# A change to a kernel

A Trainium2 kernel in raw Bass. Each change is traced through the code before it is run; then its result is given, and at the end why.

## The inputs

From the reference program:

~~~python
D_MODEL = 1024
BATCH = 1
SEQ = 512
DEPTH = 2
D_MIX = 2 * D_MODEL
D_CONV = D_MIX // 2
CONV_GROUPS = 16
SHORT_CONV = 3
D_SSM = D_MIX - D_CONV
SSM_HEADDIM = 64
SSM_HEADS = D_SSM // SSM_HEADDIM
SSM_GROUPS = 2
SSM_STATE = 128
SSM_CONV = 4
SSM_CHUNK = 128
D_XBC = D_SSM + 2 * SSM_GROUPS * SSM_STATE
D_IN = 3 * D_CONV + D_SSM + D_XBC + SSM_HEADS
SPLITS = [D_CONV, 2 * D_CONV, 3 * D_CONV, 3 * D_CONV + D_SSM, 3 * D_CONV + D_SSM + D_XBC]
PEER_HEADS = 8
PEER_KEYS = 128
PEER_EXPERTS = PEER_KEYS * PEER_KEYS
PEER_TOPK = 16
PEER_DHALF = 128
PEER_BLOCK = 128
PLE_DIM = 256
EPS = 1e-6
kernel_name = "hymba_conv_ssd_peer_trunk"
_drawn_inputs = setup_inputs
def setup_inputs(seed: int = 0) -> dict:
    key = jax.random.key(seed)
    ks = jax.random.split(key, 24)
    f32 = jnp.float32
    nrm = lambda k, shape, scale: (jax.random.normal(k, shape, f32) * scale).astype(f32)
    gain = lambda k, shape: 1.0 + 0.05 * jax.random.normal(k, shape, f32)
    dt0 = jnp.exp(jax.random.uniform(ks[7], (DEPTH, SSM_HEADS), f32) * (jnp.log(0.1) - jnp.log(0.001)) + jnp.log(0.001))
    return {
        "x": nrm(ks[0], (BATCH, SEQ, D_MODEL), 1.0),
        "p": nrm(ks[1], (DEPTH, BATCH, SEQ, PLE_DIM), 1.0),
        "norm_mix_w": gain(ks[2], (DEPTH, D_MODEL)),
        "w_in": nrm(ks[3], (DEPTH, D_MODEL, D_IN), D_MODEL ** -0.5),
        "conv_w": nrm(ks[4], (DEPTH, SHORT_CONV, D_CONV), SHORT_CONV ** -0.5),
        "mconv_w": nrm(ks[5], (DEPTH, SSM_CONV, D_XBC), SSM_CONV ** -0.5),
        "mconv_b": nrm(ks[6], (DEPTH, D_XBC), 0.01),
        "dt_bias": dt0 + jnp.log(-jnp.expm1(-dt0)),
        "a_log": jnp.log(jax.random.uniform(ks[8], (DEPTH, SSM_HEADS), f32, 1.0, 16.0)),
        "d_skip": gain(ks[9], (DEPTH, SSM_HEADS)),
        "conv_norm_w": gain(ks[10], (DEPTH, D_CONV)),
        "ssd_norm_w": gain(ks[11], (DEPTH, D_SSM)),
        "w_out": nrm(ks[12], (DEPTH, D_MIX, D_MODEL), D_MIX ** -0.5),
        "norm_ffn_w": gain(ks[13], (DEPTH, D_MODEL)),
        "peer_wq": nrm(ks[14], (DEPTH, D_MODEL, PEER_HEADS * 2 * PEER_DHALF), D_MODEL ** -0.5),
        "peer_keys": nrm(ks[15], (DEPTH, PEER_HEADS, 2, PEER_KEYS, PEER_DHALF), PEER_DHALF ** -0.5),
        "peer_u": nrm(ks[16], (DEPTH, PEER_EXPERTS, D_MODEL), D_MODEL ** -0.5),
        "peer_v": nrm(ks[17], (DEPTH, PEER_EXPERTS, D_MODEL), PEER_HEADS ** -0.5),
        "norm_ple_w": gain(ks[18], (DEPTH, D_MODEL)),
        "w_ple_gate": nrm(ks[19], (DEPTH, D_MODEL, D_MODEL), D_MODEL ** -0.5),
        "w_ple": nrm(ks[20], (DEPTH, PLE_DIM, D_MODEL), PLE_DIM ** -0.5),
        "final_norm_w": gain(ks[21], (D_MODEL,)),
    }
def setup_inputs(seed=0):
    import zlib
    import numpy as np
    out = dict(_drawn_inputs(seed))
    spreads = {}
    factors = {'mconv_b': 2.74, 'norm_ple_w': 4.253}
    for name, (base, spread) in spreads.items():
        noise = np.random.default_rng([zlib.crc32(name.encode()), seed]).standard_normal(out[name].shape)
        drawn = base * np.exp(spread * noise) if base else spread * noise
        out[name] = __import__('jax').numpy.asarray(drawn.astype(out[name].dtype))
    for name, factor in factors.items():
        out[name] = (out[name] * factor).astype(out[name].dtype)
    return out
~~~

## The kernel

This version passes the check below. Parts that the changes do not touch are left out, as marked.

~~~python
from contextlib import ExitStack
import concourse.bass as bass
from concourse import mybir
F32 = mybir.dt.float32
I32 = mybir.dt.int32
U32 = mybir.dt.uint32
ALU = mybir.AluOpType
ACT = mybir.ActivationFunctionType
AX = mybir.AxisListType
P = 128
EPS = 1e-6
NEG = -3.0e38
GELU_C = 0.7978845608028654
GELU_A = 0.044715
TOP_STAGES = 12
VEC_PER_ROUND = 399
SCA_PER_ROUND = 8
class Signal:
    def __init__(self, sem, per_turn, early=None, head=0):
        self.sem, self.per_turn, self.head = sem, per_turn, head
        self.early = per_turn if early is None else early
    def at(self, turn, n):
        if isinstance(turn, int):
            return min(turn, 2) * self.early + max(turn - 2, 0) * self.per_turn + n + self.head
        return turn * self.per_turn + (2 * self.early - 2 * self.per_turn + n + self.head)
class Steps:
    def __init__(self, per_round):
        self.n, self.per_round = 0, per_round
    def one(self):
        self.n += 1
        return 1
    def so_far(self, turn):
        if isinstance(turn, int):
            return self.n
        return turn * self.per_round + (self.n - 2 * self.per_round)
def expert_rows():
    out, slot = [], 0
    count = {"u": 0, "vector": 0, "tensor": 0}
    def row(kind, b, k):
        nonlocal slot
        who = "u" if kind == "u" else ("vector" if (k % 4 == 3 if b == 0 else k % 2 == 1) else "tensor")
        count[who] += 1
        out.append((who, b, k, slot, count[who]))
        slot += 1
    lead = 12
    for k in range(P):
        row("u", 0, k)
    out.append(("w1", 0, 0, 0, 0))
    for k in range(2):
        row("u", 1, k)
    out.append(("w2", 0, 0, 0, 0))
    for k in range(2, lead):
        row("u", 1, k)
    for k in range(lead, P):
        row("u", 1, k)
        row("v", 0, k - lead)
    out.append(("w1", 1, 0, 0, 0))
    for k in range(P - lead, P - lead + 2):
        row("v", 0, k)
    out.append(("w2", 1, 0, 0, 0))
    for k in range(P - lead + 2, P):
        row("v", 0, k)
    out.append(("add", 0, 0, 0, 0))
    for k in range(P):
        row("v", 1, k)
    out.append(("add", 1, 0, 0, 0))
    return out, count
def schedule(entries, stages):
    total = sum(w for _, w in stages)
    upto, done = {}, 0.0
    for name, w in stages:
        done += w
        upto[name] = round(entries * done / total)
    return upto
def over(ap, axis, n):
    a = ap.unsqueeze(axis)
    shape = list(a.shape)
    shape[axis] = n
    return a.to_broadcast(shape)
def trunk(nc, x, p, norm_mix_w, w_in, conv_w, mconv_w, mconv_b, dt_bias, a_log, d_skip, conv_norm_w,
          ssd_norm_w, w_out, norm_ffn_w, peer_wq, peer_keys, peer_u, peer_v, norm_ple_w, w_ple_gate,
          w_ple, final_norm_w, out):
    D = x.shape[2]
    SEQ = x.shape[1]
    DEPTH = p.shape[0]
    KT = D // P
    NBLK = SEQ // P
    HB = 2
    HALVES = NBLK // HB
    T = HB * P
    D_IN = w_in.shape[2]
    HEADS = dt_bias.shape[1]
    HD = D // HEADS
    HG = HEADS // 2
    CONV_K, MCONV_K = conv_w.shape[1], mconv_w.shape[1]
    XT = mconv_b.shape[1] // P
    PH, KEYS, EXPERTS = peer_keys.shape[1], peer_keys.shape[3], peer_u.shape[1]
    TOPK = 16
    J = 2 * PH
    assert SEQ == 2 * T and DEPTH == 2
    SLOTS = PH * TOPK
    PLE = p.shape[3]
    PT = PLE // P
    NW = 512
    TPU = NW // P
    IN_COLS = [D, D + NW, 2 * D, 2 * D + NW, 0, NW, 3 * D, 3 * D + NW] + [4 * D + NW * i for i in range(XT // TPU)]
    U_IN = 0
    U_OUT = len(IN_COLS)
    U_Q = U_OUT + 4
    U_PLE = U_Q + 4
    UNITS = U_PLE + 4
    EVEN = U_PLE - U_PLE // 2
    ODD = U_PLE // 2
    R_CONV = 0
    R_MCONV = R_CONV + CONV_K * KT
    R_MB = R_MCONV + MCONV_K * XT
    R_CN = R_MB + XT
    R_SN = R_CN + KT
    ROWS = R_SN + KT
    SMALL = 16 * 9
    RING = 8
    SUMS = 448
    BODY = 2 * RING
    entries, n_rows = expert_rows()
    tensor_rows = [sum(e[0] == "tensor" and e[1] <= b for e in entries) for b in range(HB)]
    vector_rows = [sum(e[0] == "vector" and e[1] <= b for e in entries) for b in range(HB)]
    diag_groups = [(0, 4 * q, 1, 3) for q in range(P // 4)] + [(1, 8 * q, 2, 4) for q in range(P // 8)]
    group_of, group_end, at = {}, [], 0
# ... lines 129 to 133 left out
    embed_stages = [("e_norm.a", 5), ("e_norm.b", 5), ("e_norm.c", 4), ("e0.0", 7), ("e0.1", 7), ("e1", 4), ("e2.0", 7), ("e2.1", 7), ("e3", 4), ("e4", 6)]
    mix_stages = [("norm0.a", 5), ("norm0.b", 5), ("norm0.c", 4), ("dt", 3)] + [(f"in{u}.{m}", 3.6) for u in range(U_OUT) for m in range(TPU)]
    mix_stages += [("cum0", 4), ("cum1", 4)] + [(f"ssd{i}{x}", w) for i in range(4) for x, w in (("a", 6), ("b", 6), ("c", 5))]
    mix_stages += [("post0", 4), ("post1", 4)] + [(f"out{i}.{b}", 7) for i in range(4) for b in range(HB)]
    mix_stages += [("norm1.a", 5), ("norm1.b", 5), ("norm1.c", 4)] + [(f"q{i}.{m}", 3.6) for i in range(4) for m in range(TPU)] + [("keys", 5), ("score", 5)]
    mix_stages += [(f"top{b}.{j}", 5) for b in range(HB) for j in range(TOP_STAGES)] + [("end", 1)]
    UPTO = {"mix": schedule(len(entries), mix_stages), "both": schedule(len(entries), embed_stages + mix_stages),
            "embed": schedule(len(entries), embed_stages + [("end", 300)])}
    with ExitStack() as c:
        def sb(name, shape, dt=F32):
            return c.enter_context(nc.sbuf_tensor(name, shape, dt))
        def ps(name, shape):
            return c.enter_context(nc.psum_tensor(name, shape, F32))
        def sem(name):
            return c.enter_context(nc.semaphore(name))
# ... lines 149 to 151 left out
        xf = sb("xf", [P, HB, D])
# ... lines 153 to 159 left out
        etmp = sb("etmp", [P, TPU, T])
        state = sb("state", [P, HEADS, HD])
        ring = sb("ring", [P, RING, D])
        junk = sb("junk", [P, 2, D])
        CONV_IN = KT * (CONV_K - 1 + T)
        XBC_IN = XT * (MCONV_K - 1 + T)
        arena = sb("arena", [P, 12 * D + CONV_IN + XBC_IN])
        def region(k0, shape):
            n = 1
            for s in shape:
                n *= s
            flat = arena[:, k0 * D:k0 * D + n]
            if len(shape) == 1:
                return flat
            names = "abc"[:len(shape)]
            sizes = {names[i]: shape[i] for i in range(1, len(shape))}
            return flat.rearrange(f"p ({' '.join(names)}) -> p {' '.join(names)}", **sizes)
# ... lines 177 to 188 left out
        xfn = region(12, [HB, D])
# ... lines 190 to 205 left out
        fin = sb("fin", [P, 2, NBLK])
# ... lines 207 to 228 left out
        idx_u = sb("idx_u", [P, HB, SLOTS], I32)
        gsum = sb("gsum", [P, PH])
        gate = sb("gate", [P, HB, SLOTS])
        act = sb("act", [P, HB, SLOTS])
        gl = sb("gl", [P, HB, SLOTS])
        idx_c = sb("idx_c", [P, HB, SLOTS], I32)
        gate_c = sb("gate_c", [P, HB, SLOTS])
# ... lines 236 to 303 left out
        tv_exp = Signal(sem("s_gate_exp"), 2)
        eidx_done = Signal(sem("s_eidx"), 2)
        idx_done = Signal(sem("s_idx"), 2)
        s_row = [sem(f"s_row{r}") for r in range(RING)]
        ROWS_PER_TURN = 2 * T // RING
        handed = Signal(sem("s_handed"), 1)
        used = {"u": Signal(sem("s_u_used"), n_rows["u"]), "vector": Signal(sem("s_v_added"), n_rows["vector"]),
                "tensor": Signal(sem("s_v_multiplied"), n_rows["tensor"])}
        gelu_raw = Signal(sem("s_gelu_raw"), 2)
        gelu_exp = Signal(sem("s_gelu_exp"), 2)
        w_done = Signal(sem("s_weights"), 2)
        diag_done = Signal(sem("s_diag"), len(diag_groups))
        added = Signal(sem("s_block_added"), 2)
        held = sem("s_held")
# ... lines 318 to 321 left out
        turn_end = sem("s_turn_end")
# ... lines 323 to 325 left out
        s_finsq = sem("s_final_sumsq")
        s_out = sem("s_out")
        def turn_barrier(eng, turn):
            eng.drain()
            eng.sem_inc(turn_end, 1)
            eng.wait_ge(turn_end, (turn + 1) * 5)
            eng.sem_inc(held, 1)
        x_v = x.rearrange("o (b p) d -> p (o b) d", p=P)
        out_v = out.rearrange("o (b p) d -> p (o b) d", p=P)
# ... lines 335 to 350 left out
        def _(sp):
            def stream(src, par, turn, pos):
                if pos >= 2:
                    sp.wait_ge(proj.sem, proj.at(turn, pos - 1))
                    sp.sem_inc(held, 1)
                sp.dma_start(wbuf[:, par, 0:src.shape[1], :], src).then_inc(w_in_sem[par].sem, 16)
            def load_gain(row):
                sp.dma_start(gain[:, :], row.to_broadcast([P, D])).then_inc(gains.sem, 16)
            def embed(turn, half, layer, pos0):
                load_gain(norm_ple_w[layer:layer + 1, :])
                sp.dma_start(ptok[:, :, :], p_v[:, bass.ds(half * HB + layer * NBLK, HB), :]).then_inc(p_in.sem, 16)
                for i in range(4):
                    n, g = divmod(i, 2)
                    view, kt = ((wg_v, KT), (wp_v, PT))[g]
                    stream(view[:, layer * kt:(layer + 1) * kt, n * NW:(n + 1) * NW], i % 2, turn, pos0 + i)
            def mix(turn, half, layer, early):
                pos0 = 0 if early else 4
                norms = 0 if early else 1
                def load_unit(u):
                    if u < U_OUT:
                        src = win_v[:, layer * KT:(layer + 1) * KT, IN_COLS[u]:IN_COLS[u] + NW]
                    elif u < U_Q:
                        n, g = divmod(u - U_OUT, 2)
                        src = wout_v[:, (2 * layer + g) * KT:(2 * layer + g + 1) * KT, n * NW:(n + 1) * NW]
                    else:
                        n = u - U_Q
                        src = wq_v[:, layer * KT:(layer + 1) * KT, n * NW:(n + 1) * NW]
                    stream(src, u % 2, turn, pos0 + u)
                if not early:
                    sp.wait_ge(xns.sem, xns.at(turn, 2))
                    sp.sem_inc(held, 1)
                load_gain(norm_mix_w[layer:layer + 1, :])
                load_unit(0)
                for r0, n, view in rows:
                    sp.dma_start(params[r0:r0 + n, :], view[layer * n:(layer + 1) * n, :]).then_inc(small.sem, 16)
                sp.dma_start(wdt[:, :, :], win_v[:, layer * KT:(layer + 1) * KT, D_IN - HEADS:D_IN]).then_inc(small.sem, 16)
                sp.dma_start(dtb[:, :], dt_bias[layer:layer + 1, :].to_broadcast([P, HEADS])).then_inc(small.sem, 16)
                sp.dma_start(alog[:, :], a_log[layer:layer + 1, :].to_broadcast([P, HEADS])).then_inc(small.sem, 16)
                sp.dma_start(dall[:, :], d_skip[layer:layer + 1, :].to_broadcast([P, HEADS])).then_inc(small.sem, 16)
                for u in range(1, U_OUT):
                    load_unit(u)
                sp.wait_ge(xns.sem, xns.at(turn, norms * HB + 2))
                sp.sem_inc(held, 1)
                load_gain(norm_ffn_w[layer:layer + 1, :])
                for u in range(U_OUT, U_Q):
                    load_unit(u)
                sp.wait_ge(out_used.sem, out_used.at(turn, 4))
                sp.sem_inc(held, 1)
                sp.dma_start(keys.rearrange("p q d -> p (q d)"), keys_v[layer * P:(layer + 1) * P, :]).then_inc(keys_in.sem, 16)
                for u in range(U_Q, U_PLE):
                    load_unit(u)
# ... lines 402 to 416 left out
            for b in range(NBLK):
                sp.wait_ge(s_fin, b + 1)
                sp.dma_start(out_v[:, b, :], ring[:, b, :]).then_inc(s_out, 16)
            sp.wait_ge(s_out, 16 * NBLK)
        @block.gpsimd
        def _(g):
            g.memset(ident[:, :], 0.0).then_inc(s_const, 1)
            g.memset(ones[:, :], 1.0).then_inc(s_const, 1)
            g.iota(iota_i[:, :], pattern=[[1, TOPK]], base=0, channel_multiplier=0).then_inc(s_const, 1)
            g.wait_ge(s_const, 3)
            g.affine_select(out=ident[:, :], in_=ident[:, :], compare_op=ALU.not_equal, fill=1.0, base=0,
                            pattern=[[-1, P]], channel_multiplier=1).then_inc(s_const, 1)
            g.affine_select(out=causalT[:, :], in_=ones[:, :], compare_op=ALU.is_ge, fill=0.0, base=0,
                            pattern=[[1, P]], channel_multiplier=-1).then_inc(s_const, 1)
            g.wait_ge(s_const, 5)
            turn_barrier(g, 0)
            with g.Fori(0, 2 * HALVES) as bgt:
                g.wait_ge(handed.sem, handed.at(bgt, 1))
                g.sem_inc(held, 1)
                consumer = {}
                for who, b, k, slot, nth in entries:
                    if who not in used:
                        continue
                    if who == "tensor" and group_of[b, k][1] == 0:
                        q = group_of[b, k][0]
                        _, k0, st, n = diag_groups[q]
                        if q in (0, P // 4):
                            g.wait_ge(w_done.sem, w_done.at(bgt, b + 1))
                        if q >= 2:
                            g.wait_ge(used["tensor"].sem, used["tensor"].at(bgt, group_end[q - 2]))
                        g.sem_inc(held, 1)
                        g.tensor_tensor(diag[:, q % 2, 0:n, :], over(ident[:, :], 1, n),
                                        over(gl[:, b, k0:k0 + st * (n - 1) + 1:st], 2, P), ALU.mult).then_inc(diag_done.sem, 1)
                    if slot >= RING:
                        last, count = consumer[slot - RING]
                        g.wait_ge(used[last].sem, used[last].at(bgt, count))
                        g.sem_inc(held, 1)
                    consumer[slot] = (who, nth)
                    g.indirect_dma_start(
                        out=ring[:, slot % RING, :], out_offset=None, in_=u_rows if who == "u" else v_rows,
                        in_offset=bass.IndirectOffsetOnAxis(ap=idx_c[:, b, k:k + 1], axis=0),
                    ).then_inc(s_row[slot % RING], 16)
                turn_barrier(g, bgt + 1)
        @block.scalar
        def _(s):
            own = Steps(SCA_PER_ROUND)
            def idle(stage):
                pass
            def follow(kind, bgt):
                done = [0]
                def background(stage):
                    for who, b, k, slot, nth in entries[done[0]:UPTO[kind][stage]]:
                        if who == "w1":
                            s.wait_ge(gelu_raw.sem, gelu_raw.at(bgt, b + 1))
                            s.activation(gl[:, b, :], gl[:, b, :], ACT.Exp, scale=-2.0 * GELU_C).then_inc(gelu_exp.sem, 1)
                    done[0] = UPTO[kind][stage]
                return background
            def norm(turn, half, n, name, background):
                for b in range(HB):
                    hb = h[:, bass.ds(half * HB + b, 1), :].rearrange("p o d -> p (o d)")
                    m = s.activation(etmp[:, 0:4, :].rearrange("p a b -> p (a b)"), hb, ACT.Square,
                                     accum_out=ss[:, b:b + 1])
                    if b == HB - 1:
                        m.then_inc(sumsq.sem, 1)
                    else:
                        m.then_inc(s_sca, own.one())
                        s.wait_ge(s_sca, own.so_far(turn))
                        s.sem_inc(held, 1)
                background(name + ".b")
                s.wait_ge(meansq.sem, meansq.at(turn, n + 1))
                s.activation(rstd[:, :], ss[:, :], ACT.Ln).then_inc(s_sca, own.one())
                s.wait_ge(s_sca, own.so_far(turn))
                s.activation(rstd[:, :], rstd[:, :], ACT.Exp, scale=-0.5).then_inc(rstds.sem, 1)
                background(name + ".c")
                for b in range(HB):
                    s.wait_ge(tr_done.sem, tr_done.at(turn, n * HB + b + 1))
                    s.copy(xnT[:, :, b * P:(b + 1) * P],
                           ppf[:, b * D:(b + 1) * D].rearrange("p (a b) -> p a b", b=P)).then_inc(xnT_done.sem, 1)
            def embed(turn, half, n0, pos0, background):
                background("e_norm.a")
                if n0:
                    s.wait_ge(pg_used.sem, pg_used.at(turn, 2 * n0))
                    s.sem_inc(held, 1)
                norm(turn, half, n0, "e_norm", background)
                s.wait_ge(pT_tr.sem, pT_tr.at(turn, n0 + 1))
                s.copy(pT, pxt).then_inc(pT_cp.sem, 1)
                for n in range(2):
                    background(f"e{2 * n}.1")
                    s.wait_ge(proj.sem, proj.at(turn, pos0 + 2 * n + 1))
                    if n:
                        s.wait_ge(pg_used.sem, pg_used.at(turn, 2 * n0 + n))
                    else:
                        s.wait_ge(xnT_done.sem, xnT_done.at(turn, 2 * n0 + 2))
                    s.activation(etmp[:, :, :].rearrange("p a b -> p (a b)"), pp[:, 0].rearrange("p a b -> p (a b)"),
                                 ACT.Exp, scale=-1.0).then_inc(pg_exp.sem, 1)
            def mix(turn, half, early, background):
# ... lines 513 to 599 left out
                for b in range(HB):
# ... lines 601 to 608 left out
                    s.wait_ge(tv_sub.sem, tv_sub.at(turn, b + 1))
                    s.activation(gate[:, b, :], gate[:, b, :], ACT.Exp).then_inc(tv_exp.sem, 1)
                background("end")
            s.wait_ge(s_const, 5)
            s.wait_ge(s_hload, 16)
            mix(0, 0, True, idle)
            turn_barrier(s, 0)
            s.wait_ge(handed.sem, handed.at(0, 1))
            mix(1, 1, True, follow("mix", 0))
            turn_barrier(s, 1)
            before = own.n
            with s.Fori(0, HALVES) as half:
                turn = half + HALVES
                s.wait_ge(handed.sem, handed.at(turn - 1, 1))
                s.sem_inc(held, 1)
                background = follow("both", turn - 1)
                embed(turn, half, 0, 0, background)
# ... lines 626 to 634 left out
            embed(turn, 1, 1, 4, idle)
            s.wait_ge(pg_used.sem, pg_used.at(turn, 4))
            for b in range(NBLK):
                s.activation(junk[:, b % 2, :], h[:, b, :], ACT.Square, accum_out=fin[:, 0, b:b + 1]).then_inc(s_finsq, 1)
                s.wait_ge(s_finsq, b + 1)
            s.wait_ge(s_finsq, NBLK + 1)
            s.activation(fin[:, 1, :], fin[:, 1, :], ACT.Ln).then_inc(s_finsq, 1)
            s.wait_ge(s_finsq, NBLK + 2)
            s.activation(fin[:, 1, :], fin[:, 1, :], ACT.Exp, scale=-0.5).then_inc(s_finsq, 1)
        @block.vector
        def _(v):
            own = Steps(VEC_PER_ROUND)
            def h_of(half, b):
                return h[:, bass.ds(half * HB + b, 1), :].rearrange("p o d -> p (o d)")
            def h_cols(half, b, c0, n):
                return h[:, bass.ds(half * HB + b, 1), c0:c0 + n].rearrange("p o d -> p (o d)")
            def idle(stage):
                pass
            def follow(kind, bgt, bg_half, turn):
                done = [0]
                def row_in(slot):
                    v.wait_ge(s_row[slot % RING], (bgt * ROWS_PER_TURN + (slot // RING + 1)) * 16)
                def background(stage):
                    for who, b, k, slot, nth in entries[done[0]:UPTO[kind][stage]]:
                        if who == "u":
                            row_in(slot)
                            if nth > 2:
                                v.wait_ge(used["u"].sem, used["u"].at(bgt, nth - 2))
                            v.scalar_tensor_tensor(out=junk[:, (nth - 1) % 2, :], in0=ring[:, slot % RING, :], scalar=1.0,
                                                   in1=xf[:, b, :], op0=ALU.mult, op1=ALU.mult,
                                                   accum_out=act[:, b, k:k + 1]).then_inc(used["u"].sem, 1)
                        elif who == "vector":
                            row_in(slot)
                            if nth > 1:
                                v.wait_ge(used["vector"].sem, used["vector"].at(bgt, nth - 1))
                            v.sem_inc(held, 1)
                            v.scalar_tensor_tensor(out=h_of(bg_half, b), in0=ring[:, slot % RING, :],
                                                   scalar=gl[:, b, k:k + 1], in1=h_of(bg_half, b), op0=ALU.mult,
                                                   op1=ALU.add).then_inc(used["vector"].sem, 1)
                        elif who == "w1":
                            v.wait_ge(used["u"].sem, used["u"].at(bgt, (b + 1) * P))
                            v.tensor_tensor(gl[:, b, :], act[:, b, :], act[:, b, :], ALU.mult).then_inc(s_vec, own.one())
                            v.wait_ge(s_vec, own.so_far(turn))
                            v.tensor_scalar(gl[:, b, :], gl[:, b, :], GELU_A, 1.0, ALU.mult, ALU.add).then_inc(s_vec, own.one())
                            v.wait_ge(s_vec, own.so_far(turn))
                            v.tensor_tensor(gl[:, b, :], gl[:, b, :], act[:, b, :], ALU.mult).then_inc(gelu_raw.sem, 1)
                        elif who == "w2":
                            v.wait_ge(gelu_exp.sem, gelu_exp.at(bgt, b + 1))
                            v.tensor_scalar_add(gl[:, b, :], gl[:, b, :], 1.0).then_inc(s_vec, own.one())
                            v.wait_ge(s_vec, own.so_far(turn))
                            v.reciprocal(gl[:, b, :], gl[:, b, :]).then_inc(s_vec, own.one())
                            v.wait_ge(s_vec, own.so_far(turn))
                            v.tensor_tensor(gl[:, b, :], gl[:, b, :], act[:, b, :], ALU.mult).then_inc(s_vec, own.one())
                            v.wait_ge(s_vec, own.so_far(turn))
                            v.tensor_tensor(gl[:, b, :], gl[:, b, :], gate_c[:, b, :], ALU.mult).then_inc(w_done.sem, 1)
                            v.wait_ge(w_done.sem, w_done.at(bgt, b + 1))
                        elif who == "add":
                            v.wait_ge(used["tensor"].sem, used["tensor"].at(bgt, tensor_rows[b]))
                            v.wait_ge(used["vector"].sem, used["vector"].at(bgt, vector_rows[b]))
                            v.sem_inc(held, 1)
                            v.tensor_tensor(h_of(bg_half, b), h_of(bg_half, b), pv[:, :], ALU.add).then_inc(added.sem, 1)
                    done[0] = UPTO[kind][stage]
                return background
            def hand_over(turn):
                v.tensor_copy(xf[:, :, :], xfn)
                v.tensor_copy(gate_c[:, :, :], gate[:, :, :])
                v.tensor_copy(idx_c[:, :, :], idx_u[:, :, :]).then_inc(handed.sem, 1)
                v.wait_ge(handed.sem, handed.at(turn - 1, 1))
                v.sem_inc(held, 1)
            def norm(turn, half, n, out_rows, name, background):
                background(name + ".b")
                v.wait_ge(sumsq.sem, sumsq.at(turn, n + 1))
                v.tensor_scalar(ss[:, :], ss[:, :], 1.0 / D, EPS, ALU.mult, ALU.add).then_inc(meansq.sem, 1)
                v.wait_ge(gains.sem, gains.at(turn, 16 * (n + 1)))
                v.wait_ge(rstds.sem, rstds.at(turn, n + 1))
                for b in range(HB):
                    v.scalar_tensor_tensor(out=out_rows[:, b, :], in0=h_of(half, b), scalar=rstd[:, b:b + 1], in1=gain[:, :],
                                           op0=ALU.mult, op1=ALU.mult).then_inc(xns.sem, 1)
            def silu_tail(turn, out, e, arg, signal):
                v.tensor_scalar_add(e, e, 1.0).then_inc(s_vec, own.one())
                v.wait_ge(s_vec, own.so_far(turn))
                v.reciprocal(e, e).then_inc(s_vec, own.one())
                v.wait_ge(s_vec, own.so_far(turn))
                v.tensor_tensor(out, e, arg, ALU.mult).then_inc(signal.sem, 1)
            def embed(turn, half, n0, pos0, background):
                norm(turn, half, n0, xtmp, "e_norm", background)
                e2 = etmp[:, :, :].rearrange("p a b -> p (a b)")
                for n in range(2):
                    background(f"e{2 * n + 1}")
                    v.wait_ge(pg_exp.sem, pg_exp.at(turn, 2 * n0 + n + 1))
                    v.tensor_scalar_add(e2, e2, 1.0).then_inc(s_vec, own.one())
                    v.wait_ge(s_vec, own.so_far(turn))
                    v.reciprocal(e2, e2).then_inc(s_vec, own.one())
                    v.wait_ge(s_vec, own.so_far(turn))
                    v.wait_ge(proj.sem, proj.at(turn, pos0 + 2 * n + 2))
                    v.tensor_tensor(e2, e2, pp[:, 1].rearrange("p a b -> p (a b)"), ALU.mult).then_inc(s_vec, own.one())
                    v.wait_ge(s_vec, own.so_far(turn))
                    for b in range(HB):
                        hh = h_cols(half, b, n * NW, NW)
                        m = v.tensor_tensor(hh, hh, e2[:, b * NW:(b + 1) * NW], ALU.add)
                    m.then_inc(pg_used.sem, 1)
            def clear():
                v.memset(conv_past[:, :, :], 0.0)
                v.memset(xbc_past[:, :, :], 0.0)
                v.memset(state[:, :, :], 0.0).then_inc(s_vec, own.one())
                v.wait_ge(s_vec, own.n)
            def mix(turn, half, early, background):
# ... lines 742 to 784 left out
                    def tap(j, t):
                        return paramsT[:, R_CONV + j * KT + t:R_CONV + j * KT + t + 1]
# ... lines 787 to 808 left out
                    def mtap(j, t):
                        return paramsT[:, R_MCONV + j * XT + t:R_MCONV + j * XT + t + 1]
# ... lines 811 to 878 left out
                v.wait_ge(s_vec, own.so_far(turn))
                v.tensor_tensor(sums[:, 0:HB], sums[:, 0:HB], sums[:, HB:2 * HB], ALU.add).then_inc(s_vec, own.one())
                v.wait_ge(s_vec, own.so_far(turn))
                v.tensor_scalar(ss2[:, :, 0], sums[:, 0:HB], 1.0 / D, EPS, ALU.mult, ALU.add)
                v.tensor_scalar(ss2[:, :, 1], sums[:, 2 * HB:3 * HB], 1.0 / D, EPS, ALU.mult,
                                ALU.add).then_inc(ss2_ms.sem, 1)
                v.wait_ge(rstd2s.sem, rstd2s.at(turn, 1))
                for i in range(4):
# ... lines 887 to 896 left out
                background("norm1.a")
                norm(turn, half, n0 + 1, xfn, "norm1", background)
                for b in range(HB):
                    background(f"top{b}.0")
                    v.wait_ge(score_cp.sem, score_cp.at(turn, b + 1))
                    v.sem_inc(held, 1)
                    for j in range(J):
                        v.max(out=sv[:, j, 0:8], in_=sc[:, j, :]).then_inc(s_vec, own.one())
# ... lines 905 to 927 left out
                    v.tensor_tensor(cand[:, :, :, :], over(svp[:, :, 0, :], 3, TOPK), over(svp[:, :, 1, :], 2, TOPK),
                                             ALU.add).then_inc(s_vec, own.one())
                    background(f"top{b}.5")
                    v.wait_ge(s_vec, own.so_far(turn))
# ... lines 932 to 965 left out
                    for s_ in range(2):
# ... lines 967 to 971 left out
                        v.wait_ge(s_vec, own.so_far(turn))
                        v.tensor_reduce(out=ei[:, s_, :], in_=hot, axis=AX.X, op=ALU.add).then_inc(s_vec, own.one())
                        v.wait_ge(s_vec, own.so_far(turn))
                    v.scalar_tensor_tensor(out=eidx[:, :], in0=ei[:, 0, :], scalar=float(KEYS), in1=ei[:, 1, :],
                                                    op0=ALU.mult, op1=ALU.add).then_inc(s_vec, own.one())
                    v.wait_ge(s_vec, own.so_far(turn))
                    if not early:
                        v.tensor_scalar_add(eidx[:, :], eidx[:, :], float(EXPERTS)).then_inc(s_vec, own.one())
                        v.wait_ge(s_vec, own.so_far(turn))
                    v.tensor_copy(idx_u[:, b, :], eidx[:, :]).then_inc(idx_done.sem, 1)
                    background(f"top{b}.11")
                    v.wait_ge(tv_exp.sem, tv_exp.at(turn, b + 1))
                    v.tensor_reduce(out=gsum[:, :], in_=gb, axis=AX.X, op=ALU.add).then_inc(s_vec, own.one())
                    v.wait_ge(s_vec, own.so_far(turn))
                    v.reciprocal(gsum[:, :], gsum[:, :]).then_inc(s_vec, own.one())
# ... lines 987 to 991 left out
            v.tensor_copy(iota_f[:, :], iota_i[:, :]).then_inc(s_vec, own.one())
            clear()
            v.wait_ge(s_hload, 16)
            mix(0, 0, True, idle)
            turn_barrier(v, 0)
            hand_over(1)
            mix(1, 1, True, follow("mix", 0, 0, 1))
            clear()
            turn_barrier(v, 1)
            before = own.n
            with v.Fori(0, HALVES) as half:
                turn = half + HALVES
                hand_over(turn)
                background = follow("both", turn - 1, 1 - half, turn)
                embed(turn, half, 0, 0, background)
                mix(turn, half, False, background)
                turn_barrier(v, turn)
            assert own.n - before == VEC_PER_ROUND, f"vec_turn={own.n - before}"
            own.n += VEC_PER_ROUND
            turn = 2 * HALVES
            hand_over(turn)
            background = follow("embed", turn - 1, 1, turn)
            embed(turn, 0, 0, 0, background)
            background("end")
            turn_barrier(v, turn)
            embed(turn, 1, 1, 4, idle)
            v.wait_ge(s_finsq, NBLK)
            v.tensor_scalar(fin[:, 1, :], fin[:, 0, :], 1.0 / D, EPS, ALU.mult, ALU.add).then_inc(s_finsq, 1)
            v.wait_ge(gains.sem, gains.at(turn, 16 * 3))
            v.wait_ge(s_finsq, NBLK + 3)
            for b in range(NBLK):
                v.scalar_tensor_tensor(out=ring[:, b, :], in0=h[:, b, :], scalar=fin[:, 1, b:b + 1], in1=gain[:, :],
                                       op0=ALU.mult, op1=ALU.mult).then_inc(s_fin, 1)
        @block.tensor
        def _(t):
            etf = etmp[:, :, :].rearrange("p a b -> p (a b)")
            def idle(stage):
                pass
            def follow(kind, bgt):
                done = [0]
                def background(stage):
                    for who, b, k, slot, nth in entries[done[0]:UPTO[kind][stage]]:
                        if who != "tensor":
                            continue
                        q, j = group_of[b, k]
                        first = k == 0
                        last = (b == 0 and k == P - 2) or (b == 1 and k == P - 2)
                        if j == 0:
                            t.wait_ge(diag_done.sem, diag_done.at(bgt, q + 1))
                        if first and b:
                            t.wait_ge(added.sem, added.at(bgt, b))
                        t.wait_ge(s_row[slot % RING], (bgt * ROWS_PER_TURN + (slot // RING + 1)) * 16)
                        for n in range(D // NW):
                            mm = t.matmul(pv[:, n * NW:(n + 1) * NW], diag[:, q % 2, j, :],
                                          ring[:, slot % RING, n * NW:(n + 1) * NW], start=first, stop=last)
                        mm.then_inc(used["tensor"].sem, 1)
                    done[0] = UPTO[kind][stage]
                return background
            def block_of(tile, k, b):
                return tile[:, k, b * P:(b + 1) * P]
            def norm_T(turn, n, rows_in, name, background):
                background(name + ".c")
                for b in range(HB):
                    t.wait_ge(xns.sem, xns.at(turn, n * HB + b + 1))
                    for k in range(KT):
                        mm = t.transpose(ppf[:, b * D + k * P:b * D + (k + 1) * P], rows_in[:, b, k * P:(k + 1) * P],
                                         ident[:, :])
                    mm.then_inc(tr_done.sem, 1)
            def embed(turn, n0, pos0, background):
                background("e_norm.a")
                t.wait_ge(p_in.sem, p_in.at(turn, 16 * (n0 + 1)))
                for b in range(HB):
                    for k in range(PT):
                        m_ = b * PT + k
                        mm = t.transpose(px[:, m_ * P:(m_ + 1) * P], ptok[:, b, k * P:(k + 1) * P], ident[:, :])
                mm.then_inc(pT_tr.sem, 1)
                norm_T(turn, n0, xtmp, "e_norm", background)
                for i in range(4):
                    n, g = divmod(i, 2)
                    if g == 0:
                        background(f"e{i}.0")
                        if i == 0:
                            t.wait_ge(xnT_done.sem, xnT_done.at(turn, n0 * HB + HB))
                        else:
                            t.wait_ge(pg_exp.sem, pg_exp.at(turn, 2 * n0 + n))
                    else:
                        background(f"e{i}")
                        if i == 1:
                            t.wait_ge(pT_cp.sem, pT_cp.at(turn, n0 + 1))
                        else:
                            t.wait_ge(pg_used.sem, pg_used.at(turn, 2 * n0 + n))
                    t.wait_ge(w_in_sem[g].sem, w_in_sem[g].at(turn, 16 * (2 * n0 + n + 1)))
                    nk = (KT, PT)[g]
                    for b in range(HB):
                        if g == 0 and b:
                            background(f"e{i}.1")
                        for k in range(nk):
                            lhs = pT[:, b * PT + k, :] if g else block_of(xnT, k, b)
                            mm = t.matmul(pp[:, g, b, :], lhs, wbuf[:, g, k, :], start=(k == 0), stop=(k == nk - 1))
                    mm.then_inc(proj.sem, 1)
            def mix(turn, early, background):
                n0 = 0 if early else 1
                def weights(u):
                    t.wait_ge(w_in_sem[u % 2].sem, w_in_sem[u % 2].at(turn, 16 * (u // 2 + 1 + 2 * n0)))
                def tiles_unit(u, name):
                    weights(u)
                    for m in range(TPU):
                        if m:
                            background(f"{name}.{m}")
                        for k in range(KT):
                            mm = t.matmul(ppt[:, u % 2, m, :], wbuf[:, u % 2, k, m * P:(m + 1) * P], xnT[:, k, :],
                                          start=(k == 0), stop=(k == KT - 1))
                    mm.then_inc(proj.sem, 1)
# ... lines 1105 to 1206 left out
                background("end")
            t.wait_ge(s_const, 5)
            t.sem_inc(proj.sem, 1)
            mix(0, True, idle)
            turn_barrier(t, 0)
            mix(1, True, follow("mix", 0))
            turn_barrier(t, 1)
# ... lines 1214 to 1225 left out
_INS = ['x', 'p', 'norm_mix_w', 'w_in', 'conv_w', 'mconv_w', 'mconv_b', 'dt_bias', 'a_log', 'd_skip', 'conv_norm_w',
        'ssd_norm_w', 'w_out', 'norm_ffn_w', 'peer_wq', 'peer_keys', 'peer_u', 'peer_v', 'norm_ple_w', 'w_ple_gate',
        'w_ple', 'final_norm_w']
def kernel(**inputs):
# ... lines 1230 to 1235 left out
    for name in _INS:
        a = _np.ascontiguousarray(inputs[name])
        arrays[f"in_{name}_dram"] = a
        args.append(nc.dram_tensor(f"in_{name}_dram", a.shape, _mybir.dt.from_np(a.dtype), kind="ExternalInput").ap())
    shape = inputs["x"].shape
    args.append(nc.dram_tensor("out_0_dram", shape, _mybir.dt.float32, kind="ExternalOutput").ap())
# ... lines 1242 to 1245 left out
~~~

## The check

Each version is built for the chip and then run in the instruction-level simulator with its race detector on. The run must end, and the outputs must be finite and agree with the reference within bounds. A version can fail by a data race, a semaphore race, a deadlock, NaN or inf, wrong values, a read of memory that it has not written, or a refusal by the build. The simulator fills memory that was never written with NaN and refuses most reads of bytes that still belong to an earlier tile.

## Change 1, to the kernel above

~~~diff
--- before.py
+++ after.py
@@ -13,6 +13,7 @@
 GELU_C = 0.7978845608028654
 GELU_A = 0.044715
 TOP_STAGES = 12
+LEAD = 96
 VEC_PER_ROUND = 399
 SCA_PER_ROUND = 8
 class Signal:
@@ -65,12 +66,12 @@
         row("v", 1, k)
     out.append(("add", 1, 0, 0, 0))
     return out, count
-def schedule(entries, stages):
+def schedule(first, last, stages):
     total = sum(w for _, w in stages)
-    upto, done = {}, 0.0
+    upto, done = {"start": first}, 0.0
     for name, w in stages:
         done += w
-        upto[name] = round(entries * done / total)
+        upto[name] = first + round((last - first) * done / total)
     return upto
 def over(ap, axis, n):
     a = ap.unsqueeze(axis)
@@ -118,9 +119,8 @@
     R_SN = R_CN + KT
     ROWS = R_SN + KT
     SMALL = 16 * 9
-    RING = 8
+    RING = 10
     SUMS = 448
-    BODY = 2 * RING
     entries, n_rows = expert_rows()
     tensor_rows = [sum(e[0] == "tensor" and e[1] <= b for e in entries) for b in range(HB)]
     vector_rows = [sum(e[0] == "vector" and e[1] <= b for e in entries) for b in range(HB)]
@@ -137,8 +137,13 @@
     mix_stages += [("post0", 4), ("post1", 4)] + [(f"out{i}.{b}", 7) for i in range(4) for b in range(HB)]
     mix_stages += [("norm1.a", 5), ("norm1.b", 5), ("norm1.c", 4)] + [(f"q{i}.{m}", 3.6) for i in range(4) for m in range(TPU)] + [("keys", 5), ("score", 5)]
     mix_stages += [(f"top{b}.{j}", 5) for b in range(HB) for j in range(TOP_STAGES)] + [("end", 1)]
-    UPTO = {"mix": schedule(len(entries), mix_stages), "both": schedule(len(entries), embed_stages + mix_stages),
-            "embed": schedule(len(entries), embed_stages + [("end", 300)])}
+    lead_stages = [(name, w if name.startswith("top1") else 0) for name, w in mix_stages]
+    UPTO = {"lead": schedule(0, LEAD, lead_stages), "mix": schedule(LEAD, len(entries), mix_stages),
+            "both": schedule(0, len(entries), embed_stages + mix_stages),
+            "embed": schedule(0, len(entries), embed_stages + [("end", 300)])}
+    first_done = entries.index(("add", 0, 0, 0, 0)) + 1
+    assert first_done <= UPTO["mix"]["top1.0"] and first_done <= UPTO["both"]["top1.0"]
+    assert LEAD <= P
     with ExitStack() as c:
         def sb(name, shape, dt=F32):
             return c.enter_context(nc.sbuf_tensor(name, shape, dt))
@@ -160,7 +165,6 @@
         etmp = sb("etmp", [P, TPU, T])
         state = sb("state", [P, HEADS, HD])
         ring = sb("ring", [P, RING, D])
-        junk = sb("junk", [P, 2, D])
         CONV_IN = KT * (CONV_K - 1 + T)
         XBC_IN = XT * (MCONV_K - 1 + T)
         arena = sb("arena", [P, 12 * D + CONV_IN + XBC_IN])
@@ -304,11 +308,11 @@
         tv_exp = Signal(sem("s_gate_exp"), 2)
         eidx_done = Signal(sem("s_eidx"), 2)
         idx_done = Signal(sem("s_idx"), 2)
-        s_row = [sem(f"s_row{r}") for r in range(RING)]
-        ROWS_PER_TURN = 2 * T // RING
-        handed = Signal(sem("s_handed"), 1)
-        used = {"u": Signal(sem("s_u_used"), n_rows["u"]), "vector": Signal(sem("s_v_added"), n_rows["vector"]),
-                "tensor": Signal(sem("s_v_multiplied"), n_rows["tensor"])}
+        row_in = [Signal(sem(f"s_row{r}"), 16 * len(range(r, sum(n_rows.values()), RING))) for r in range(RING)]
+        handed = Signal(sem("s_handed"), 2)
+        used = {"u": Signal(sem("s_u_used"), n_rows["u"], head=n_rows["u"]),
+                "vector": Signal(sem("s_v_added"), n_rows["vector"], head=n_rows["vector"]),
+                "tensor": Signal(sem("s_v_multiplied"), n_rows["tensor"], head=n_rows["tensor"])}
         gelu_raw = Signal(sem("s_gelu_raw"), 2)
         gelu_exp = Signal(sem("s_gelu_exp"), 2)
         w_done = Signal(sem("s_weights"), 2)
@@ -328,7 +332,7 @@
         def turn_barrier(eng, turn):
             eng.drain()
             eng.sem_inc(turn_end, 1)
-            eng.wait_ge(turn_end, (turn + 1) * 5)
+            eng.wait_ge(turn_end, (turn + 1) * 4)
             eng.sem_inc(held, 1)
         x_v = x.rearrange("o (b p) d -> p (o b) d", p=P)
         out_v = out.rearrange("o (b p) d -> p (o b) d", p=P)
@@ -429,14 +433,18 @@
             g.affine_select(out=causalT[:, :], in_=ones[:, :], compare_op=ALU.is_ge, fill=0.0, base=0,
                             pattern=[[1, P]], channel_multiplier=-1).then_inc(s_const, 1)
             g.wait_ge(s_const, 5)
-            turn_barrier(g, 0)
+            g.sem_inc(used["u"].sem, n_rows["u"])
+            g.sem_inc(used["vector"].sem, n_rows["vector"])
+            g.sem_inc(used["tensor"].sem, n_rows["tensor"])
+            rows_of = [e for e in entries if e[0] in used]
+            before_turn = {slot % RING: (who, nth) for who, _, _, slot, nth in rows_of}
             with g.Fori(0, 2 * HALVES) as bgt:
                 g.wait_ge(handed.sem, handed.at(bgt, 1))
                 g.sem_inc(held, 1)
-                consumer = {}
-                for who, b, k, slot, nth in entries:
-                    if who not in used:
-                        continue
+                for i, (who, b, k, slot, nth) in enumerate(rows_of):
+                    if who == "u" and b == 1 and k == 0:
+                        g.wait_ge(handed.sem, handed.at(bgt, 2))
+                        g.sem_inc(held, 1)
                     if who == "tensor" and group_of[b, k][1] == 0:
                         q = group_of[b, k][0]
                         _, k0, st, n = diag_groups[q]
@@ -448,22 +456,23 @@
                         g.tensor_tensor(diag[:, q % 2, 0:n, :], over(ident[:, :], 1, n),
                                         over(gl[:, b, k0:k0 + st * (n - 1) + 1:st], 2, P), ALU.mult).then_inc(diag_done.sem, 1)
                     if slot >= RING:
-                        last, count = consumer[slot - RING]
+                        last, _, _, _, count = rows_of[i - RING]
                         g.wait_ge(used[last].sem, used[last].at(bgt, count))
-                        g.sem_inc(held, 1)
-                    consumer[slot] = (who, nth)
+                    else:
+                        last, count = before_turn[slot]
+                        g.wait_ge(used[last].sem, used[last].at(bgt, count - n_rows[last]))
+                    g.sem_inc(held, 1)
                     g.indirect_dma_start(
                         out=ring[:, slot % RING, :], out_offset=None, in_=u_rows if who == "u" else v_rows,
                         in_offset=bass.IndirectOffsetOnAxis(ap=idx_c[:, b, k:k + 1], axis=0),
-                    ).then_inc(s_row[slot % RING], 16)
-                turn_barrier(g, bgt + 1)
+                    ).then_inc(row_in[slot % RING].sem, 16)
         @block.scalar
         def _(s):
             own = Steps(SCA_PER_ROUND)
             def idle(stage):
                 pass
             def follow(kind, bgt):
-                done = [0]
+                done = [UPTO[kind]["start"]]
                 def background(stage):
                     for who, b, k, slot, nth in entries[done[0]:UPTO[kind][stage]]:
                         if who == "w1":
@@ -611,15 +620,15 @@
                 background("end")
             s.wait_ge(s_const, 5)
             s.wait_ge(s_hload, 16)
-            mix(0, 0, True, idle)
+            mix(0, 0, True, follow("lead", 0))
             turn_barrier(s, 0)
-            s.wait_ge(handed.sem, handed.at(0, 1))
+            s.wait_ge(handed.sem, handed.at(0, 2))
             mix(1, 1, True, follow("mix", 0))
             turn_barrier(s, 1)
             before = own.n
             with s.Fori(0, HALVES) as half:
                 turn = half + HALVES
-                s.wait_ge(handed.sem, handed.at(turn - 1, 1))
+                s.wait_ge(handed.sem, handed.at(turn - 1, 2))
                 s.sem_inc(held, 1)
                 background = follow("both", turn - 1)
                 embed(turn, half, 0, 0, background)
@@ -635,7 +644,7 @@
             embed(turn, 1, 1, 4, idle)
             s.wait_ge(pg_used.sem, pg_used.at(turn, 4))
             for b in range(NBLK):
-                s.activation(junk[:, b % 2, :], h[:, b, :], ACT.Square, accum_out=fin[:, 0, b:b + 1]).then_inc(s_finsq, 1)
+                s.activation(xf[:, b % 2, :], h[:, b, :], ACT.Square, accum_out=fin[:, 0, b:b + 1]).then_inc(s_finsq, 1)
                 s.wait_ge(s_finsq, b + 1)
             s.wait_ge(s_finsq, NBLK + 1)
             s.activation(fin[:, 1, :], fin[:, 1, :], ACT.Ln).then_inc(s_finsq, 1)
@@ -651,20 +660,16 @@
             def idle(stage):
                 pass
             def follow(kind, bgt, bg_half, turn):
-                done = [0]
-                def row_in(slot):
-                    v.wait_ge(s_row[slot % RING], (bgt * ROWS_PER_TURN + (slot // RING + 1)) * 16)
+                done = [UPTO[kind]["start"]]
                 def background(stage):
                     for who, b, k, slot, nth in entries[done[0]:UPTO[kind][stage]]:
                         if who == "u":
-                            row_in(slot)
-                            if nth > 2:
-                                v.wait_ge(used["u"].sem, used["u"].at(bgt, nth - 2))
-                            v.scalar_tensor_tensor(out=junk[:, (nth - 1) % 2, :], in0=ring[:, slot % RING, :], scalar=1.0,
+                            v.wait_ge(row_in[slot % RING].sem, row_in[slot % RING].at(bgt, 16 * (slot // RING + 1)))
+                            v.scalar_tensor_tensor(out=ring[:, slot % RING, :], in0=ring[:, slot % RING, :], scalar=1.0,
                                                    in1=xf[:, b, :], op0=ALU.mult, op1=ALU.mult,
                                                    accum_out=act[:, b, k:k + 1]).then_inc(used["u"].sem, 1)
                         elif who == "vector":
-                            row_in(slot)
+                            v.wait_ge(row_in[slot % RING].sem, row_in[slot % RING].at(bgt, 16 * (slot // RING + 1)))
                             if nth > 1:
                                 v.wait_ge(used["vector"].sem, used["vector"].at(bgt, nth - 1))
                             v.sem_inc(held, 1)
@@ -695,11 +700,11 @@
                             v.tensor_tensor(h_of(bg_half, b), h_of(bg_half, b), pv[:, :], ALU.add).then_inc(added.sem, 1)
                     done[0] = UPTO[kind][stage]
                 return background
-            def hand_over(turn):
-                v.tensor_copy(xf[:, :, :], xfn)
-                v.tensor_copy(gate_c[:, :, :], gate[:, :, :])
-                v.tensor_copy(idx_c[:, :, :], idx_u[:, :, :]).then_inc(handed.sem, 1)
-                v.wait_ge(handed.sem, handed.at(turn - 1, 1))
+            def hand_over(bgt, b):
+                v.tensor_copy(xf[:, b, :], xfn[:, b, :])
+                v.tensor_copy(gate_c[:, b, :], gate[:, b, :])
+                v.tensor_copy(idx_c[:, b, :], idx_u[:, b, :]).then_inc(handed.sem, 1)
+                v.wait_ge(handed.sem, handed.at(bgt, b + 1))
                 v.sem_inc(held, 1)
             def norm(turn, half, n, out_rows, name, background):
                 background(name + ".b")
@@ -898,6 +903,8 @@
                 norm(turn, half, n0 + 1, xfn, "norm1", background)
                 for b in range(HB):
                     background(f"top{b}.0")
+                    if b:
+                        hand_over(turn, 0)
                     v.wait_ge(score_cp.sem, score_cp.at(turn, b + 1))
                     v.sem_inc(held, 1)
                     for j in range(J):
@@ -992,16 +999,16 @@
             v.tensor_copy(iota_f[:, :], iota_i[:, :]).then_inc(s_vec, own.one())
             clear()
             v.wait_ge(s_hload, 16)
-            mix(0, 0, True, idle)
+            mix(0, 0, True, follow("lead", 0, 0, 0))
             turn_barrier(v, 0)
-            hand_over(1)
+            hand_over(0, 1)
             mix(1, 1, True, follow("mix", 0, 0, 1))
             clear()
             turn_barrier(v, 1)
             before = own.n
             with v.Fori(0, HALVES) as half:
                 turn = half + HALVES
-                hand_over(turn)
+                hand_over(turn - 1, 1)
                 background = follow("both", turn - 1, 1 - half, turn)
                 embed(turn, half, 0, 0, background)
                 mix(turn, half, False, background)
@@ -1009,7 +1016,7 @@
             assert own.n - before == VEC_PER_ROUND, f"vec_turn={own.n - before}"
             own.n += VEC_PER_ROUND
             turn = 2 * HALVES
-            hand_over(turn)
+            hand_over(turn - 1, 1)
             background = follow("embed", turn - 1, 1, turn)
             embed(turn, 0, 0, 0, background)
             background("end")
@@ -1028,7 +1035,7 @@
             def idle(stage):
                 pass
             def follow(kind, bgt):
-                done = [0]
+                done = [UPTO[kind]["start"]]
                 def background(stage):
                     for who, b, k, slot, nth in entries[done[0]:UPTO[kind][stage]]:
                         if who != "tensor":
@@ -1040,7 +1047,7 @@
                             t.wait_ge(diag_done.sem, diag_done.at(bgt, q + 1))
                         if first and b:
                             t.wait_ge(added.sem, added.at(bgt, b))
-                        t.wait_ge(s_row[slot % RING], (bgt * ROWS_PER_TURN + (slot // RING + 1)) * 16)
+                        t.wait_ge(row_in[slot % RING].sem, row_in[slot % RING].at(bgt, 16 * (slot // RING + 1)))
                         for n in range(D // NW):
                             mm = t.matmul(pv[:, n * NW:(n + 1) * NW], diag[:, q % 2, j, :],
                                           ring[:, slot % RING, n * NW:(n + 1) * NW], start=first, stop=last)
@@ -1207,7 +1214,7 @@
                 background("end")
             t.wait_ge(s_const, 5)
             t.sem_inc(proj.sem, 1)
-            mix(0, True, idle)
+            mix(0, True, follow("lead", 0))
             turn_barrier(t, 0)
             mix(1, True, follow("mix", 0))
             turn_barrier(t, 1)
~~~

### Trace

1. The diff, in order.
- `LEAD = 96`. `schedule` takes `first, last` and adds a `"start"` key.
- `RING` goes from 8 to 10; `BODY` goes; `junk` goes.
- `UPTO` gains `"lead"`, with weight only on names starting `top1`; "mix" starts at 96. Three conditions are asserted.
- `s_row` becomes `row_in` Signals with a count per slot. `handed` has 2 per turn. `used[...]` get a head equal to their row count.
- `turn_barrier` counts 4 engines.
- gpsimd: no barriers, three head increments, `before_turn`, a second `handed` wait before the first u row of block 1.
- scalar: lead background, `handed.at(.., 2)`, final squares go into `xf`.
- vector: u products go into the ring slot in place; `hand_over(bgt, b)` copies one block; a call sits inside `mix` at `b == 1`.
- tensor: lead background, `row_in` waits.

2. Build asserts. `entries` holds 512 rows plus 6 markers, 518. Before `("add", 0)`: 128 u, w1, 2, w2, 10, 232, w1, 2, w2, 10, which is 388, so `first_done` = 389. XT = 12 and TPU = 4 give `U_OUT` = 11, so the mix weights are 17 + 158.4 + 8 + 68 + 8 + 56 + 14 + 57.6 + 10 + 120 + 1 = 518. Through `top1.0` the sum is 397 + 60 + 5 = 462. Mix: 96 + 422·462/518 ≈ 472. Both: 518·(56+462)/574 ≈ 467. Both exceed 389, and 96 ≤ 128. The asserts hold.

3. Space. The ring adds 2·1024·4 = 8192 bytes per partition; `junk` gave up 2·1024·4 = 8192. The net is zero.

4. Ring slots across turns. 512 rows over 10 slots: slots 0 and 1 take 52 rows, the others 51. `row_in` counts 16·52 or 16·51 per turn, matching `len(range(r, 512, 10))`. For slot 0, the third row (slot 20) waits for 48 in turn 0, and in turn 1 for 832 + 48. This agrees with the increments. `before_turn` keeps the last writer per residue, and `count - n_rows[last]` with the head gives, in bgt 0, `count`, already covered by the initial `sem_inc`. In bgt 1 it gives n_rows + count, the true end of the previous user. That closes.

5. Is the in-place u product safe? `ring[:, slot % RING, :]` is read and written elementwise with the same pattern, and the refill of that slot waits for `used["u"]` at that row's count. The next user is ordered behind the write, and the removed `nth - 2` wait guarded only `junk`.

6. Overwriting block 0 while old rows use it. `hand_over(turn, 0)` writes `xf[:, 0]`, `gate_c[:, 0]`, `idx_c[:, 0]`. By then, in "mix" and "both", the entries through `("add", 0)` have been traced on the vector queue, which waits for all tensor and vector rows of block 0. Each such row's gather had landed before use, so the index reads are over.

7. The barrier count. gpsimd drops both its calls, leaving sp, scalar, vector, tensor: 4. Parts of sp are left out, but the code before counted 5 with gpsimd.

8. Now the first trip of the lead. The "lead" total is 12·5 = 60, since all other stages weigh 0. `upto["top0.11"]` = 0; `upto["top1.0"]` = round(96·5/60) = 8; `upto["top1.1"]` = 16; finally 96. So the first eight entries, u rows 0 to 7 of block 0, fall in stage `top1.0`.

9. Where does the vector queue meet that stage, relative to the hand-over that starts the gathers? The loop reads, in order:
`background(f"top{b}.0")`
`if b:` / `hand_over(turn, 0)`.
At turn 0, `b == 1`, `background("top1.0")` runs first. It emits for entry 0 `v.wait_ge(row_in[slot % RING].sem, row_in[slot % RING].at(bgt, 16 * (slot // RING + 1)))`, with bgt 0 and slot 0: `s_row0` ≥ 16.

10. Who raises `s_row0`? Only the `indirect_dma_start(...).then_inc(row_in[slot % RING].sem, 16)` on gpsimd; no head is given to `row_in`. Before the first gather gpsimd executes `g.wait_ge(handed.sem, handed.at(bgt, 1))`. For the loop's first trip the register form gives 0·2 + (2·2 − 2·2 + 1 + 0) = 1, so `s_handed` must be 1.

11. Who raises `s_handed`? The only printed increment is `v.tensor_copy(idx_c[:, b, :], idx_u[:, b, :]).then_inc(handed.sem, 1)` in `hand_over`. The first call in issue order is `hand_over(0, 0)` in `mix` of turn 0, behind the eight u rows of step 9 on the same queue. The other calls, `hand_over(0, 1)` and later, are further behind.

12. Can the vector engine pass the wait and run the copy? The Trainium skill's page on PSUM states that the VectorE queue is strict FIFO, and each engine has one instruction stream. A wait at its head holds everything behind it. So vector waits for `s_row0` = 16, gpsimd waits for `s_handed` = 1, and the increment of `s_handed` sits behind vector's wait. The cycle needs no timing and involves no left-out line, unless one increments `handed`; the Signal's uses printed show none.

13. Does the same order hurt later turns? In turn 1 the "mix" rows at `top1.0` belong to bgt 0, already handed over by `hand_over(0, 0)` and `hand_over(0, 1)`. So only the lead, whose rows belong to the very block handed over in that turn, is caught.

14. The `gate` copy. The last write of `gate[:, 0, :]` lies in lines left out, so whether it is waited for before `hand_over(0, 0)` cannot be settled; it would come after the stop anyway.

15. Weighing. The certain fault is the cycle of steps 8 to 12, met on the first turn on every schedule, before any output exists. The run is forecast to stop with vector at the `s_row0` wait, gpsimd at the `s_handed` wait and the others at their next dependence or the turn barrier. The slot counts, space and asserts all close.

Verdict before the run: it deadlocks (chance of passing: 3 in 100).

### Result

The version deadlocked.

~~~text
DeadlockException: Deadlock detected!
simulate(): machine quiescent with 17 timeline(s) still parked — deadlock:
  core 0 I-11350: parked on SemWait { wait: SyncWait { sync_type: semaphore, id: 186, ant_name: Some("s_turn_end"), wait_mode: sem_ge_imm, wait_value: Some(4), wait_reg: None }, receive_overhead_ns: 12 }
  core 0 I-125: parked on SemWait { wait: SyncWait { sync_type: semaphore, id: 186, ant_name: Some("s_turn_end"), wait_mode: sem_ge_imm, wait_value: Some(4), wait_reg: None }, receive_overhead_ns: 0 }
  core 0 I-420: parked on SemWait { wait: SyncWait { sync_type: semaphore, id: 172, ant_name: Some("s_handed"), wait_mode: sem_ge_reg, wait_value: None, wait_reg: Some("Pool_tmp_417") }, receive_overhead_ns: 8 }
  core 0 I-4302: parked on SemWait { wait: SyncWait { sync_type: semaphore, id: 158, ant_name: Some("s_gate_raw"), wait_mode: sem_ge_imm, wait_value: Some(2), wait_reg: None }, receive_overhead_ns: 8 }
  core 0 I-5308: parked on SemWait { wait: SyncWait { sync_type: semaphore, id: 162, ant_name: Some("s_row0"), wait_mode: sem_ge_imm, wait_value: Some(16), wait_reg: None }, receive_overhead_ns: 7 }
[cut]
~~~

## Trying a fix

Steps 8 to 12 found it: I-5308 waits for `s_row0` at 16 and I-420 for `s_handed`, the cycle of vector and gpsimd. The hand-over must precede `top1.0`; its assert must then bound `top0.11`, and a drain must cover block 0's likely last `gate` write.

~~~diff
--- before.py
+++ after.py
@@ -143,5 +143,5 @@
             "embed": schedule(0, len(entries), embed_stages + [("end", 300)])}
     first_done = entries.index(("add", 0, 0, 0, 0)) + 1
-    assert first_done <= UPTO["mix"]["top1.0"] and first_done <= UPTO["both"]["top1.0"]
+    assert first_done <= UPTO["mix"]["top0.11"] and first_done <= UPTO["both"]["top0.11"]
     assert LEAD <= P
     with ExitStack() as c:
@@ -903,7 +903,8 @@
                 norm(turn, half, n0 + 1, xfn, "norm1", background)
                 for b in range(HB):
+                    if b:
+                        v.drain()
+                        hand_over(turn, 0)
                     background(f"top{b}.0")
-                    if b:
-                        hand_over(turn, 0)
                     v.wait_ge(score_cp.sem, score_cp.at(turn, b + 1))
                     v.sem_inc(held, 1)
~~~

The copy of `idx_c[:, 0, :]` now raises `s_handed` to 1 before vector waits for `s_row0`, so the gathers can start. Through `top0.11` the weights give about 468 for "mix" and 463 for "both", above 389, so block 0's old rows are finished first. `drain` changes no count. The risk is a race that the deadlock hid: gathers that cross turns without gpsimd's barrier, or left-out accesses to `gate`. The printed waits cover the rest. Chance of passing: 82 in 100.

The patched version passed the check.

The patched version passed, so the cycle is gone in the simulator; it was not run on a chip. Moving `hand_over` ahead of `top1.0` cures the fault and keeps the lead rows. "a drain must cover" is not shown: `v.drain()` rests on a guess at left-out `gate` lines. No other printed place needs mending.

## Why change 1 failed

The rule comes from the code: an increment that lets a producer start has to stand, on an in-order queue, ahead of any wait for what that producer delivers only after it. Before the change, each `hand_over` ran before the background that used its rows, and the first turn had none (`idle`).

A chip would hang too (not run): the cycle is in the program, and the Trainium skill says VectorE's queue is strict FIFO.

The trace in hindsight. The forecast was right. Steps 8 to 12 decided it and hold. Step 11 rested on printed uses of `handed`, and step 7's count of 4 on `sp` lines left out; the patched version completes with that count. Step 14's doubt about `gate` stayed open in the failing run, which stopped first. The patched version met no race in the simulator, but it drains vector before the hand-over, so its pass does not show whether the left-out lines already wait for that write.

To carry over. When one in-order queue both signals a producer to start and waits for what that producer delivers, check that the increment stands ahead of the first wait that depends on it. Here that is the hand-over's increment and the wait for the gathered rows. Trace the first turn too, where no earlier increment can have started the producer.
